# A change to a kernel

A Trainium2 kernel in raw Bass. Each change is traced through the code before it is run; then its result is given, and at the end why.

## The inputs

From the reference program:

~~~python
D_MODEL = 1024
BATCH = 1
SEQ = 128
DEPTH = 2
DEC_BATCH = 1
DEC_SEQ = 128
PAST_LEN = 128
GRID_W = 64
EPS = 1e-6
MIN_GATE = 1e-30
ROPE_BASE = 10000.0
Q_BLOCK = 128
H_DA = 8
DA_QK = 32
DA_V = 64
H_RET = 4
RET_DK = 64
RET_DV = 64
RET_CHUNK = 64
H_HG = 4
HG_DK = 64
HG_DV = 64
HG_CHUNK = 16
D_DA_QK = H_DA * 2 * DA_QK
D_DA_V = H_DA * DA_V
D_RET_QK = H_RET * RET_DK
D_RET_V = H_RET * RET_DV
D_HG_K = H_HG * HG_DK
D_HG_V = H_HG * HG_DV
IN_SPLITS = (D_DA_QK, D_DA_QK, D_DA_V,
             D_RET_QK, D_RET_QK, D_RET_V, D_RET_V,
             D_HG_K, D_HG_K, D_HG_K, D_HG_V, D_HG_V)
D_IN = 2 * D_DA_QK + D_DA_V + 2 * D_RET_QK + 2 * D_RET_V + 3 * D_HG_K + 2 * D_HG_V
D_MIX = D_DA_V + D_RET_V + D_HG_V
N_EXPERTS = 16
N_GROUPS = 4
EXPERTS_PER_GROUP = 4
TOP_K = 2
D_EXPERT = 512
MASKED_SCORE = -2.0
kernel_name = "hybrid_diffusion_prefix_step"
~~~

The reference program's inputs, by name, type and shape:

~~~text
x_prompt: float32 [1, 128, 1024]
x_sample: float32 [1, 128, 1024]
cache_k: float32 [1, 2, 128, 8, 2, 32]
cache_v: float32 [1, 2, 128, 8, 64]
state_ret: float32 [1, 2, 2, 4, 64, 64]
state_hgrn: float32 [1, 2, 2, 4, 64, 64]
c: float32 [1, 1024]
c_ctx: float32 [1024]
w_in: float32 [2, 1024, 3840]
w_out: float32 [2, 1024, 1024]
w_ada: float32 [2, 1024, 6144]
b_ada: float32 [2, 6144]
norm_mix: float32 [2, 1024]
norm_ffn: float32 [2, 1024]
da_qnorm: float32 [2, 32]
da_knorm: float32 [2, 32]
da_lambda: float32 [2, 4, 32]
da_subln: float32 [2, 64]
ret_decay: float32 [2, 2, 4]
ret_norm: float32 [2, 64]
hg_lb: float32 [2, 256]
hg_norm: float32 [2, 64]
w_router: float32 [1024, 16]
router_bias: float32 [16]
w_gate: float32 [2, 16, 1024, 512]
w_up: float32 [2, 16, 1024, 512]
w_down: float32 [2, 16, 512, 1024]
~~~

## The kernel

This version passes the check below. Parts that the changes do not touch are left out, as marked.

~~~python
import itertools
import math
from contextlib import ExitStack
import numpy as np
import concourse.bass as bass
from concourse import mybir
from concourse.alu_op_type import AluOpType as ALU
P = 128
D = 1024
KC = D // P
L = 2
NG = 2
D_IN = 3840
NH, DQ, DV = 8, 32, 64
HR, DR = 4, 64
NE, DE = 16, 512
KE = DE // P
SLOTS = 64
EPS = 1e-6
NLV = 7
RING = 6
# ... lines 22 to 29 stand in the diff
N_TOK = 2560
LN_LOW = 2.0 ** -60
GRID_W = 64
def host_constants():
    t = np.arange(P)
    c = {}
    c["ident"] = np.eye(P)
    masks = []
    for lv in range(NLV):
        b = 1 << lv
# ... lines 40 to 49 left out
    at = [(32 * (2 * a + h), g) for h in range(2) for a in range(2) for g in range(NG)]
    c["pickm"] = np.stack([t == row + g for row, g in at], 1)
    at = [(32 * j, g) for j in range(4) for g in range(NG)]
    c["pickg"] = np.stack([(t == row + g) | (t == row + NG) for row, g in at], 1)
    rows = P // GRID_W
    inv = 10000.0 ** (-np.arange(DQ // 4) / (DQ // 4))
# ... lines 56 to 58 left out
    c["sin"] = np.stack([-sn, sn], -1).reshape(P, DQ)
# ... lines 60 to 106 left out
    def before(self, sem, l=None):
        return self.value(sem, f"L{self.l if l is None else l}", 0)
    def of(self, *label, l=None):
        return self.sem(self.find(label, l)[0])
    def at(self, *label, l=None):
        return self.value(*self.find(label, l))
# ... lines 113 to 141 left out
def build(nc, io, known, final=False):
# ... lines 143 to 149 left out
    with ExitStack() as ctx:
# ... lines 151 to 157 left out
        ps = ctx.enter_context(nc.psum_tensor("ps", [P, 8, BLK], f32))
        ring = sb("ring", RING, KH, BLK)
        x = sb("x", NG, D)
        proj = sb("proj", NG, N_TOK)
        xs = sb("xs", NG, D)
        hnT = sb("hnT", KC, NG * P)
        modX, modG = sb("modX", BLK), sb("modG", L, BLK)
# ... lines 165 to 170 left out
        wqk, lamp = sb("wqk", 2, DQ), sb("lamp", 4, DQ)
        subln, rnorm, hnorm = sb("subln", DV), sb("rnorm", DR), sb("hnorm", DR)
        rdec, rdecH = sb("rdec", 2 * HR), sb("rdecH", 2, HR // 2)
        ctxk, ctxv = sb("ctxk", BLK), sb("ctxv", BLK)
        s0r, s0h = sb("s0r", 2, HR, DR), sb("s0h", HR, DR)
# ... lines 176 to 179 left out
        sq, t1, nsq = sb("sq", D), sb("t1", D), sb("nsq", BLK)
# ... lines 181 to 186 left out
        kd = sb("kd", 2, HR, 2 * DR)
        qT, kTs, cT = sb("qT", NG, 4, P), sb("kT", 4, P), sb("cT", 4, 2, P)
        eP = sb("eP", 2, 4 * BLK)
        wT = sb("wT", 2, 2 * BLK)
        rqT, rkT = sb("rqT", 2, NG * P), sb("rkT", 2, NG * P)
        rqi = sb("rqi", 2, HR // 2, P)
        rA = sb("rA", NG, HR, P)
        stout = sb("stout", 2, HR, DR)
# ... lines 195 to 199 left out
        pf = proj[:].rearrange("p g n -> p (g n)")
# ... lines 201 to 204 left out
        seat, seatG, seatT = (pf[:, 4 * D + i * NG * P:4 * D + (i + 1) * NG * P].rearrange("p (g s) -> p g s", g=NG) for i in range(3))
        rows = xs[:].rearrange("p g (k q) -> p g k q", k=KC)
        gbuf1 = xy[:].rearrange("p a h t -> p a (h t)")
        gbuf2 = eP[:].rearrange("p a n -> p (a n)")[:, 0:NG * D].rearrange("p (g n) -> p g n", g=NG)
        swish_of = {"gg": sq[:, 0:BLK].rearrange("p (g n) -> p g n", g=NG), "rg": sq[:, BLK:D].rearrange("p (g n) -> p g n", g=NG)}
        zero = e2[:, 0, 0:BLK // 2]
        zeros = zero.bitcast(mybir.dt.bfloat16)
        def tok(g):
            return slice(g * P, (g + 1) * P)
        def half_blocks(a, lv, z):
            return a.rearrange("p h (n z b) -> p h n z b", z=2, b=1 << lv)[:, :, :, z]
        def block_products(lv):
            n = P >> lv
            if lv == 0:
                return F[:].rearrange("p h (g n) -> p h g n", g=NG)
            base = sum(HR * NG * (P >> i) for i in range(1, lv))
# ... lines 221 to 227 left out
        w_ada = ap["w_ada"].rearrange("l (p k) (v n) -> p l k v n", k=KC, n=D)
# ... lines 229 to 237 left out
        def one(i):
            return slice(i, i + 1)
# ... lines 240 to 243 left out
        def _(sp):
# ... lines 245 to 249 left out
            def load(dst_cols, src):
# ... lines 251 to 257 left out
                sp.dma_start(dst_cols(s), src).then_inc(S(f"slot{s}_loaded"), 16)
# ... lines 259 to 262 left out
            for l in range(L):
# ... lines 264 to 269 left out
                for (name, col, n), behind in zip(IN_BLOCKS, ADA_BEHIND[l]):
# ... lines 271 to 299 left out
        def _(pe):
# ... lines 301 to 323 left out
            def bank_of_transposes(label, sources, b=None):
                if b is None:
                    b = (0, 3)[n_tr[0] % 2]
                    n_tr[0] += 1
                pe.wait_ge(S(f"bank{b}_free"), c.claim(b))
                for i, src in enumerate(sources):
                    last = nc.tensor.transpose(ps[:, b, i * P:(i + 1) * P], src, C["ident"][:])
                    if i < len(sources) - 1:
                        pay(last)
                last.then_inc(c.fills(b, *label), 1)
# ... lines 334 to 336 left out
            def transposed(stage, rows):
                for g in range(NG):
                    pe.wait_ge(c.of(rows, g), c.at(rows, g))
                    xv = xs[:, g].rearrange("p (q k) -> p k q", k=KC)
                    for h in range(2):
                        bank_of_transposes((stage + "T", g, h), [xv[:, 4 * h + k, :] for k in range(4)])
# ... lines 343 to 350 left out
            def ada_step(l, what, k):
# ... lines 352 to 361 left out
                if k == KC - 1:
                    last.then_inc(c.fills(b, "ada", l, what), 1)
            def ada_steps(n):
                for _ in range(n):
                    if ada_done[c.l] < len(LATER[c.l]):
                        ada_step(*LATER[c.l][ada_done[c.l]])
                        ada_done[c.l] += 1
            for l in range(L):
# ... lines 370 to 396 left out
                turn_of_banks = itertools.cycle((2, 3, 0))
                def next_bank():
                    b = next(turn_of_banks)
# ... lines 400 to 414 left out
                def by_head_pair(a, ss):
                    b = next_bank()
                    for hp in range(2):
                        for k in range(KC):
                            col = 256 * a + P * hp
                            last = mm(ps[:, b, 256 * hp:256 * (hp + 1)], ring[:, ss[k // KH], k % KH, col:col + P], hnT[:, k, :], start=(k == 0), stop=(k == KC - 1))
                            if not (hp and k == KC - 1):
                                pay(last)
                    last.then_inc(c.fills(b, "projP", "r", a), 1)
                    if a:
                        owed.extend(ss)
                def by_token(name, g, half, ss, b=None):
                    b = next_bank() if b is None else b
                    for k in range(KH):
                        last = mm(ps[:, b, :], hnT[:, KH * half + k, tok(g)], ring[:, ss[half], k, :], start=(half == 0 and k == 0), stop=(half == 1 and k == KH - 1))
                        if not (half and k == KH - 1):
                            pay(last)
                    if half:
                        last.then_inc(c.fills(b, "projP", name, g), 1)
                    if g:
                        owed.append(ss[half])
                    return b
# ... lines 437 to 444 left out
                def level(g, lv):
# ... lines 446 to 448 left out
                    pe.wait_ge(c.of("hX", g, lv), c.at("hX", g, lv))
                    pe.wait_ge(c.of("hY", g, lv), c.at("hY", g, lv))
                    for h in range(HR):
                        for r, (keys, queries) in enumerate(((X, Y), (Y, X))):
                            q = slice(64 * r, 64 * r + 64)
                            to = ps[:, b + r, 64 * h:64 * (h + 1)].rearrange("p (n b) -> p n b", b=1 << lv)
                            moving = half_blocks(queries[q, h:h + 1, tok(g)], lv, 1 - r).rearrange("p o n b -> p (o n) b")
                            last = mm(to, keys[q, h, tok(g)], moving, start=True, stop=True)
                            if h == HR - 1:
                                last.then_inc(c.fills(b + r, "hS", g, lv, r), 1)
                            else:
                                pay(last)
                def hg_values(g):
                    pe.wait_ge(c.of("projS", "i", g), c.at("projS", "i", g))
                    if g:
                        pe.wait_ge(c.of("hM", g), c.at("hM", g))
                    b = next_bank()
                    pe.wait_ge(c.of("hA", g, NLV - 1), c.at("hA", g, NLV - 1))
                    for h in range(HR):
                        to = ps[:, b, h * DR:(h + 1) * DR]
                        last = mm(to, A[:, g, h, :], proj[:, g, T_GI + h * DR:T_GI + (h + 1) * DR], start=True, stop=not g)
                        if g:
                            last = mm(to, F[:, h, tok(g)], s0h[:, h, :], start=False, stop=True)
                    last.then_inc(c.fills(b, "ho", g), 1)
                def hg_keys():
                    pe.wait_ge(c.of("hM", 0), c.at("hM", 0))
                    bank_of_transposes(("hkd",), [F[:, h, tok(0)] for h in range(HR)], next(turn_of_banks))
                def end_state(i, name, vals):
                    b = next_bank()
                    pe.wait_ge(c.of(name + "kdS"), c.at(name + "kdS"))
                    for h in range(HR):
                        last = mm(ps[:, b, h * DR:(h + 1) * DR], kd[:, i, h, :], proj[:, 0, vals + h * DR:vals + (h + 1) * DR], start=True, stop=True)
                    last.then_inc(c.fills(b, name + "state"), 1)
                def da_transposes(g):
                    pe.wait_ge(c.of("qkn", g), c.at("qkn", g))
                    bank_of_transposes(("daqT", g), [proj[:, g, T_Q + m * P:T_Q + (m + 1) * P] for m in range(4)], next(turn_of_banks))
                    bank_of_transposes(("dakT", g), [proj[:, g, T_K + m * P:T_K + (m + 1) * P] for m in range(4)], next(turn_of_banks))
                def da_scores(g, p):
# ... lines 487 to 490 left out
                    pe.wait_ge(c.of("kT", g), c.at("kT", g))
                    if g:
                        pe.wait_ge(c.of("kTc", g), c.at("kTc", g))
                    for mi in range(nm):
                        m = p * nm + mi
                        for j in range(4):
                            q = slice(DQ * j, DQ * (j + 1))
                            keys = cT[q, m].rearrange("p a t -> p (a t)") if g else kTs[q, m]
# ... lines 499 to 501 left out
                def da_weights(g, p):
                    s, n = eslot(g, p), (1 + g) * P
                    pe.wait_ge(c.of("wP", g, p), c.at("wP", g, p))
                    for i in range(2):
                        srcs = [eP[:, s, 2 * hd * n + i * P:2 * hd * n + (i + 1) * P] if g else eP[:, s, 2 * (4 * i + hd) * n:(2 * (4 * i + hd) + 1) * n] for hd in range(4)]
                        bank_of_transposes(("wPT", g, p, i), srcs, next(turn_of_banks))
                def da_values(g, p):
                    s, n = eslot(g, p), 8 // (1 + g)
                    pe.wait_ge(c.of("projS", "v", g), c.at("projS", "v", g))
                    b = next_bank()
                    for i in range(2):
                        if c.of("wT", g, p, i) is not S(f"bank{b}_free"):
                            pe.wait_ge(c.of("wT", g, p, i), c.at("wT", g, p, i))
                    for hd in range(n):
                        h = n * p + hd
                        for part in range(1 + g):
                            val = ctxv[:, h * DV:(h + 1) * DV] if part else proj[:, g, T_V + h * DV:T_V + (h + 1) * DV]
                            last = mm(ps[:, b, hd * DV:(hd + 1) * DV], wT[:, s, part * BLK + hd * P:part * BLK + (hd + 1) * P], val, start=(part == 0), stop=(part == g))
                    last.then_inc(c.fills(b, "dao", g, p), 1)
                def ret_scores(g):
# ... lines 522 to 525 left out
                    for hp in range(2):
                        for hl in range(2):
                            q = slice(64 * hl, 64 * hl + 64)
                            last = mm(ps[:, 4 + 2 * g + hl, hp * P:(hp + 1) * P], rkT[q, hp, tok(g)], rqT[q, hp, tok(g)], start=True, stop=True)
                            if hp:
                                last.then_inc(c.fills(4 + 2 * g + hl, "rS", g, hl), 1)
                def ret_values(g):
# ... lines 533 to 537 left out
                    for h in range(HR):
                        to = ps[:, b, h * DR:(h + 1) * DR]
                        last = mm(to, rA[:, g, h, :], proj[:, g, T_RV + h * DR:T_RV + (h + 1) * DR], start=True, stop=not g)
                        if g:
                            for d in range(2):
                                last = mm(to, rqi[:, d, h // 2, :], s0r[:, d, h, :], start=False, stop=(d == 1))
                    last.then_inc(c.fills(b, "ro", g), 1)
                blocks = {}
                def open_block(name):
# ... lines 547 to 553 stand in the diff
                ada_behind("f")
                ss = open_block("q")
# ... lines 556 to 622 stand in the diff
                bank_of_transposes(("rkd",), [rkT[:, hp, tok(0)] for hp in range(2)], next(turn_of_banks))
# ... lines 624 to 635 stand in the diff
                    ss = [slot(), slot()]
                    for g in range(NG):
                        b = 4 + 2 * (n % 2) + g
                        pe.wait_ge(S(f"bank{b}_free"), c.claim(b))
                        last = sweep(ps[:, b, 0:256], lambda k: hnT[:, k, g * P:(g + 1) * P], lambda k: ring[:, ss[k // KH], k % KH, 0:256], KC)
                        last.then_inc(c.fills(b, "out", n, g), 1)
                    owed.extend(ss)
# ... lines 643 to 654 left out
                for g in range(NG):
                    for h in range(2):
                        bank_of_transposes(("rows", g, h), [hnT[:, 4 * h + k, g * P:(g + 1) * P] for k in range(4)])
# ... lines 658 to 668 left out
                with pe.Fori(c.cum[l], c.cum[l + 1]) as r:
                    c.t = r
                    led.where = f"T{l}"
                    for t in range(TURNS):
# ... lines 673 to 695 left out
                        bank_of_transposes(("seatT",), [seatG[:, g, :] for g in range(NG)], 1)
                        pe.wait_ge(c.of("act"), c.at("act"))
                        bank_of_transposes(("actT",), [act.rearrange("p (q k) -> p k q", k=KE)[:, k, :] for k in range(KE)], 0)
# ... lines 699 to 728 left out
        def _(dve):
# ... lines 730 to 738 left out
            def cols(a, g, n, h=HR):
                return proj[:, g, a:a + n].rearrange("p (h d) -> p h d", h=h)
# ... lines 741 to 752 left out
            for l in range(L):
# ... lines 754 to 760 left out
                def modulation_by_feature(l, norm):
                    dve.wait_ge(c.of("modT", l, norm), c.at("modT", l, norm))
                    b = c.bank("modT", l, norm)
                    both = modTs[:, l, 2 * norm:2 * norm + 2]
                    tt(both.rearrange("p a k g -> p k a g"), ps[:, b, 0:2 * KC * NG].rearrange("p (k a g) -> p k a g", a=2, g=NG),
# ... lines 766 to 807 left out
                def layer_constants():
# ... lines 809 to 821 left out
                    for hl in range(2):
                        q = slice(64 * hl, 64 * hl + 64)
                        st(v.tensor_copy(rdecH[q], rdec[q].rearrange("p (r hp hl) -> p hl r hp", r=2, hl=2)[:, hl]), "rdecn", hl)
                    led.found[(led.where, "rdecn", 0)] = led.found[(led.where, "rdecn", 1)]
                def retention_decays():
                    dve.wait_ge(c.of("decT"), c.at("decT"))
                    tb = t1[:, 0:BLK].rearrange("p (h t) -> p h t", h=HR)
                    for d, half in enumerate((decT[:], tb)):
                        st(tt(half, half, C["tri"][:, d * P:(d + 1) * P].rearrange("p (o t) -> p o t", o=1).broadcast_to([P, HR, P]), ALU.mult))
                    st(tt(decT[:], decT[:], tb, ALU.add), "decS", 0)
                dhd = lambda a: a.rearrange("p (h t) -> p h t", h=2)
                lb, one_less = lbt[:, l], oml[:, l]
                def gates(p):
# ... lines 835 to 842 left out
                    for hl in range(2):
                        h = 2 * p + hl
                        for d, to in enumerate((X, Y)):
                            q = slice(64 * d, 64 * d + 64)
# ... lines 847 to 860 left out
                def swish(name, col):
                    for g in range(NG):
                        e = swish_of[name][:, g]
                        dve.wait_ge(c.of(name, g), c.at(name, g))
                        st(ts(e, e, 1.0, None, ALU.add))
                        st(v.reciprocal(e, e))
                        here = proj[:, g, col:col + 256]
                        st(tt(here, here, e, ALU.mult), name + "S", g)
                def evac_block(name):
                    dve.wait_ge(c.of("projP", name, 0), c.at("projP", name, 0))
                    b = c.bank("projP", name, 0)
                    v.tensor_copy(proj[:, 0, T_OF[name]:T_OF[name] + BLK], ps[:, b]).then_inc(c.freed(("projP", name, 0), "projS", name, 0), 1)
                    dve.wait_ge(S(c.last[0]), c.last_value())
# ... lines 874 to 879 left out
                def level(g, lv):
                    n, b = NLV - lv, 1 << lv
                    for r in range(2):
                        dve.wait_ge(c.of("hS", g, lv, r), c.at("hS", g, lv, r))
                    keep = half_blocks(X[:, :, tok(g)], lv, 0)
                    dve.wait_ge(c.of("hT", lv), c.at("hT", lv))
                    other = block_products(lv)[:, :, g].rearrange("p h (n z o) -> p h n z o", z=2, o=1)[:, :, :, 1]
                    st(tt(keep, keep, other.broadcast_to([P, HR, P // (2 * b), b]), ALU.mult), "hX", g, lv + 1)
                    for r in range(2):
                        bank = 4 + 2 * g + r
                        at = (2 * lv + r) * 64
                        mask = C["masks"][:, at:at + 64].bitcast(mybir.dt.int32).rearrange("p (o n b) -> p o n b", o=1, b=b).broadcast_to([P, HR, 64 // b, b])
                        lab = ("hA", g, lv) if r else ()
                        v.copy_predicated(out=half_blocks(A[:, g], lv, 1 - r), mask=mask, data=ps[:, bank, 0:256].rearrange("p (h n b) -> p h n b", h=HR, b=b)).then_inc(c.freed(("hS", g, lv, r), *lab), 1)
                        dve.wait_ge(S(c.last[0]), c.last_value())
                def merged(g):
                    dve.wait_ge(c.of("hY", g, NLV), c.at("hY", g, NLV))
# ... lines 897 to 913 stand in the diff
                        sn = C["sin"][:].rearrange("p (o i z) -> p o i z", o=1, z=2).broadcast_to([P, 32, DQ // 2, 2])
                        rot = t1[:].rearrange("p (a i z) -> p a i z", i=DQ // 2, z=2)
                        for z in range(2):
                            st(tt(rot[:, :, :, z], pairs[:, :, :, 1 - z], sn[:, :, :, z], ALU.mult))
                        st(tt(both, both, cs, ALU.mult))
                        st(tt(both, both, t1[:].rearrange("p (a d) -> p a d", d=DQ), ALU.add), "qkn", g)
                def group_norm(read, n, w, g, at, base):
# ... lines 921 to 931 left out
                def da_norm(g, p, *label):
                    n = 8 // (1 + g)
                    ins, _ = group_norm(("dao", g, p), n, subln, g, 16 + 4 * p, 256 * p)
# ... lines 935 to 939 left out
                def query_columns(g):
                    dve.wait_ge(c.of("daqT", g), c.at("daqT", g))
                    v.tensor_copy(qT[:, g], ps[:, c.bank("daqT", g)].rearrange("p (m t) -> p m t", m=4)).then_inc(c.freed(("daqT", g), "qT", g), 1)
                    dve.wait_ge(S(c.last[0]), c.last_value())
                def maxima(g, p):
                    nk, nm = 1 + g, 4 // (1 + g)
                    for j in range(4):
                        dve.wait_ge(c.of("score", g, p, j), c.at("score", g, p, j))
                    s = eslot(g, p)
                    n = 4 * nm
                    mx, neg = rt[:, 4 * s, :, :].rearrange("p g e -> p (g e)")[:, 0:n], rt[:, 4 * s + 1, :, :].rearrange("p g e -> p (g e)")[:, 0:n]
                    st(red(mx.rearrange("p (m j) -> p j m", j=4), ps[:, 4:8, 0:nm * nk * P].rearrange("p j (m t) -> p j m t", m=nm), ALU.max))
                    st(ts(neg, mx, -DQ ** -0.5, None, ALU.mult), "nmax", g, p)
                def differences(g, p):
# ... lines 954 to 968 left out
                        dve.wait_ge(c.of("rS", g, hl), c.at("rS", g, hl))
                        pick = lambda a: a.rearrange("p (hp hl) t -> p hl hp t", hl=2)[:, hl]
                        lab = ("rA", g) if hl else ()
                        tt(pick(rA[:, g]), ps[:, 4 + 2 * g + hl, 0:256].rearrange("p (h t) -> p h t", h=2), pick(decT[:]), ALU.mult).then_inc(c.freed(("rS", g, hl), *lab), 1)
                        dve.wait_ge(S(c.last[0]), c.last_value())
                gates(0)
                gates(1)
# ... lines 976 to 1022 stand in the diff
                da_norm(1, 1, "mixed", 1)
                for g in range(1):
                    for h in range(2):
                        dve.wait_ge(c.of("mixT", g, h), c.at("mixT", g, h))
                        b = c.bank("mixT", g, h)
                        v.tensor_copy(hnT[:, 4 * h:4 * h + 4, g * P:(g + 1) * P], ps[:, b].rearrange("p (k t) -> p k t", k=4)).then_inc(c.freed(("mixT", g, h), "mixS", g, h), 1)
                        dve.wait_ge(S(c.last[0]), c.last_value())
                for n in range(4):
                    for g in range(NG):
                        sl = slice(n * 256, (n + 1) * 256)
# ... lines 1033 to 1132 left out
                for g in range(NG):
                    for h in range(2):
                        sl = slice(h * BLK, (h + 1) * BLK)
# ... lines 1136 to 1142 left out
        def _(acte):
# ... lines 1144 to 1152 left out
            def rstd(g, cols_, n, label):
                a = stat[:, g, cols_]
                st(act_(a, a, AF.Ln, bias=epsc[:, 0:1], scale=1.0 / n))
                st(ex_(a, a, -0.5), *label)
            def evac(read, out, *label, fn=None):
                acte.wait_ge(c.of(*read), c.at(*read))
                b = c.bank(*read)
                src = ps[:, b]
                (nc.scalar.copy(out, src) if fn is None else fn(src)).then_inc(c.freed(read, *label), 1)
                acte.wait_ge(S(c.last[0]), c.last_value())
# ... lines 1163 to 1170 left out
            for l in range(L):
# ... lines 1172 to 1174 left out
                def squares(stage):
                    for g in range(NG):
# ... lines 1177 to 1181 left out
                        rstd(g, slice(2, 3), D, (stage + "r", g))
                def store(dst, src):
                    acte.dma_start(dst, src).then_inc(S("stored"), 16)
# ... lines 1185 to 1187 left out
                def modulation(l, what, norm):
                    if l and not norm:
                        acte.wait_ge(c.of("modT", 0, 1), c.at("modT", 0, 1))
                    evac(("ada", l, what), modX[:], "modX", l, norm)
# ... lines 1192 to 1201 left out
                if l == 0:
                    for h in range(2):
                        evac(("hn1T", 1, h), None, fn=lambda src: nc.scalar.copy(hnT[:, KH * h:KH * (h + 1), P:2 * P], src.rearrange("p (k t) -> p k t", k=KH)))
# ... lines 1205 to 1238 left out
                def evac_block(name):
                    evac(("projP", name, 1), proj[:, 1, T_OF[name]:T_OF[name] + BLK], "projS", name, 1)
                def swish(name, block_, col):
                    for g in range(NG):
                        acte.wait_ge(c.of("projS", block_, g), c.at("projS", block_, g))
                        st(ex_(swish_of[name][:, g], proj[:, g, col:col + 256], -1.0), name, g)
                def squares_of(n, at, name, g, *rest):
                    read = (name, g, *rest)
                    acte.wait_ge(c.of(*read), c.at(*read))
                    b = c.bank(*read)
                    st(act_(nsq[:, 0:n * 64], ps[:, b, 0:n * 64], AF.Square), "sq_" + name, g, *rest)
                    acte.wait_ge(c.of("ms_" + name, g, *rest), c.at("ms_" + name, g, *rest))
                    rstd(g, slice(at, at + n), 64, ("rs_" + name, g, *rest))
                def exponentials(g, p):
                    nk, nm, s = 1 + g, 4 // (1 + g), eslot(g, p)
                    neg, sums = (rt[:, 4 * s + i, :, :].rearrange("p g e -> p (g e)") for i in (1, 2))
                    acte.wait_ge(c.of("nmax", g, p), c.at("nmax", g, p))
                    for j in range(4):
                        for mi in range(nm):
                            i = mi * 4 + j
                            ins = ex_(eP[:, s, i * nk * P:(i + 1) * nk * P], ps[:, 4 + j, mi * nk * P:(mi + 1) * nk * P], DQ ** -0.5, bias=neg[:, i:i + 1], accum_out=sums[:, i:i + 1])
                        lab = ("expd", g, p) if j == 3 else ()
                        ins.then_inc(c.freed(("score", g, p, j), *lab), 1)
                        acte.wait_ge(S(c.last[0]), c.last_value())
                def weights(g, p):
                    s = eslot(g, p)
                    for i in range(2):
                        evac(("wPT", g, p, i), wT[:, s, i * BLK:(i + 1) * BLK], "wT", g, p, i)
                def end_state(i, name, out):
                    evac((name + "state",), None, name + "stateS", fn=lambda src: nc.scalar.copy(stout[:, i].rearrange("p h e -> p (h e)"), src[:, 0:256]))
                    for d in range(2):
                        store(ap[out][0].rearrange("l r h d e -> r d l h e")[d, :, one(l)].rearrange("d l h e -> d (l h) e"), stout[64 * d:64 * d + 64, i])
                def ret_columns(a, to, scale):
                    evac(("projP", "r", a), None, "projS", "r", a, fn=lambda src: act_(to[:].rearrange("p h t -> p (h t)"), src, AF.Copy, scale=scale))
                for p in range(2):
                    acte.wait_ge(c.of("zc", p), c.at("zc", p))
                    st(ex_(e2[:, p], e2[:, p], -1.0), "ze", p)
                for p in range(2):
                    acte.wait_ge(c.of("projP", "q", p), c.at("projP", "q", p))
# ... lines 1278 to 1329 stand in the diff
                squares("xn2")
                shifted("hn2", 1)
                evac(("router",), None, "rexp", fn=lambda src: ex_(rt[:, 0].rearrange("p g e -> p (g e)"), src[:, 0:NG * NE], -1.0))
                acte.wait_ge(c.of("stored"), c.at("stored"))
                for g in range(NG):
                    evac(("rows", g, 0), xs[:, g, 0:BLK], "rowsS", g, 0)
                acte.wait_ge(S("rounds"), l + 2)
                c.cum[l + 1] = count_of_rounds(acte, l + 1)
                with acte.Fori(c.cum[l], c.cum[l + 1]) as r:
# ... lines 1339 to 1341 left out
                    for t in range(TURNS):
                        led.turn = t
                        for half in range(2):
                            evac(("xT", half), None, "xTs", half, fn=lambda src: nc.scalar.copy(xT[:, KH * half:KH * (half + 1), :], src.rearrange("p (k s) -> p k s", k=KH)))
                        acte.wait_ge(c.of("gu", 0), c.at("gu", 0))
                        st(ex_(ge, ps[:, 2], -1.0), "gexp")
                        evac(("actT",), None, "actTs", fn=lambda src: nc.scalar.copy(actT, src.rearrange("p (k s) -> p k s", k=KE)))
                        evac(("yP", 0), ys[:, 0], "ys", 0)
# ... lines 1350 to 1357 left out
        def _(pool):
# ... lines 1359 to 1370 left out
            mods += [(badaTs[:, l_, a], bT(ap["b_ada"][one(l_), vec * D:(vec + 1) * D])) for l_ in range(L) for a, vec in enumerate((0, 1, 3, 4))]
            mods += [(lbin[64 * d:64 * d + 64, l_], ap["hg_lb"][l_]) for l_ in range(L) for d in range(2)]
            for name, lot in (("cond_dma", first), ("begin_dma", begin), ("mod_dma", mods), ("later_dma", later)):
                for dst, src in lot:
                    pool.dma_start(dst, src).then_inc(S(name), 16)
                led.made(name, (name,), 16 * len(lot))
            for l in range(L):
# ... lines 1378 to 1383 left out
                loads = [(wqk[:, 0], rb("da_qnorm", 0, DQ)), (wqk[:, 1], rb("da_knorm", 0, DQ)),
                         (lamp[:].rearrange("p a d -> p (a d)"), ap["da_lambda"].rearrange("l a d -> l (a d)")[one(l)].broadcast_to([P, 4 * DQ])),
                         (subln[:], rb("da_subln", 0, DV)), (rnorm[:], rb("ret_norm", 0, DR)), (hnorm[:], rb("hg_norm", 0, DR)),
                         (ctxk[:], ap["cache_k"][0].rearrange("l t h r d -> t l (h r d)")[:, one(l)].rearrange("t l n -> t (l n)")),
# ... lines 1388 to 1390 left out
                for i in range(2):
                    q = slice(64 * i, 64 * i + 64)
# ... lines 1393 to 1396 left out
                for dst, src in loads:
                    pool.dma_start(dst, src).then_inc(S("params"), 16)
# ... lines 1399 to 1409 left out
                for lv in range(1, NLV):
                    pairs = block_products(lv - 1).rearrange("p h g (n z) -> p (h g) n z", z=2)
                    put(g_.tensor_tensor(block_products(lv).rearrange("p h g n -> p (h g) n"), pairs[:, :, :, 0], pairs[:, :, :, 1], ALU.mult), "hT", lv)
# ... lines 1413 to 1415 left out
                for lv in range(NLV):
                    b = 1 << lv
                    for g in range(NG):
                        for r in range(2):
                            pool.wait_ge(c.of("hS", g, lv, r), c.at("hS", g, lv, r))
                        keep = half_blocks(Y[:, :, tok(g)], lv, 1)
                        other = block_products(lv)[:, :, g].rearrange("p h (n z o) -> p h n z o", z=2, o=1)[:, :, :, 0]
                        put(g_.tensor_tensor(keep, keep, other.broadcast_to([P, HR, P // (2 * b), b]), ALU.mult), "hY", g, lv + 1)
                pool.wait_ge(c.of("modG"), c.at("modG"))
                for a in range(2):
                    for h in range(2):
                        row = 32 * (2 * a + h)
                        pool.dma_start(modG[row:row + NG, l], ap["b_ada"][one(l), (2 + 3 * a) * D + h * BLK:(2 + 3 * a) * D + (h + 1) * BLK].broadcast_to([NG, BLK]), accum_op=ALU.add).then_inc(S("bias"), 16)
                led.made("bias", ("bias",), 64)
                pool.wait_ge(c.of("bias"), c.at("bias"))
                for a in range(2):
                    for h in range(2):
                        row = 32 * (2 * a + h)
                        pool.dma_start(gates_out[l, a, :, h * BLK:(h + 1) * BLK], modG[row:row + NG, l]).then_inc(S("gates_out"), 16)
                led.made("gates_out", ("gates_out",), 64)
                pool.wait_ge(c.of("gates_out"), c.at("gates_out"))
                for a, (buf, name) in enumerate(((gbuf1, "gate1"), (gbuf2, "gate2"))):
                    if a == 0:
                        for g in range(NG):
                            pool.wait_ge(c.of("hM", g), c.at("hM", g))
                            pool.wait_ge(c.of("ho", g), c.at("ho", g))
                    else:
                        for g in range(NG):
                            pool.wait_ge(c.of("dao", g, g), c.at("dao", g, g))
                    for g in range(NG):
                        pool.dma_start(buf[:, g, :], gates_out[l, a, g:g + 1].broadcast_to([P, D])).then_inc(S(name), 16)
# ... lines 1447 to 1451 left out
_OUTS = [("o_yp", (1, P, D)), ("o_ys", (1, P, D)), ("o_k", (1, L, P, NH, 2, DQ)), ("o_v", (1, L, P, NH, DV)),
         ("o_ret", (1, L, 2, HR, DR, DR)), ("o_hg", (1, L, 2, HR, DR, DR))]
def kernel(**inputs):
# ... lines 1455 to 1457 left out
    arrays["in_hg_lb"] = np.ascontiguousarray(inputs["hg_lb"].reshape(L, HR, DR).transpose(0, 2, 1))
# ... lines 1459 to 1461 left out
    for nth in range(3):
# ... lines 1463 to 1467 left out
        aps["gates"] = nc.dram_tensor("gates", (L, 2, NG, D), mybir.dt.float32, kind="Internal").ap()
# ... lines 1469 to 1472 left out
~~~

## The check

Each version is built for the chip and then run in the instruction-level simulator with its race detector on. The run must end, and the outputs must be finite and agree with the reference within bounds. A version can fail by a data race, a semaphore race, a deadlock, NaN or inf, wrong values, a read of memory that it has not written, or a refusal by the build. The simulator fills memory that was never written with NaN and refuses most reads of bytes that still belong to an earlier tile.

## Change 1, to the kernel above

~~~diff
--- before.py
+++ after.py
@@ -22,8 +22,8 @@
 KH = KC // 2
 BLK = 512
 FAR = 1024.0
-IN_BLOCKS = (("f", 2816, 512), ("q", 2560, 256), ("i", 3328, 512), ("a", 0, 512),
-             ("b", 512, 512), ("v", 1024, 512), ("s", 2048, 512), ("r", 1536, 512))
+IN_BLOCKS = (("f", 2816, 512), ("q", 2560, 256), ("a", 0, 512), ("b", 512, 512),
+             ("i", 3328, 512), ("v", 1024, 512), ("s", 2048, 512), ("r", 1536, 512))
 ADA_BEHIND = ((2, 3, 3, 3, 3, 2, 3, 2), (1, 2, 2, 3, 2, 2, 2, 1))
 T_Q, T_K, T_V, T_RV, T_RG, T_GI, T_GG = 0, 512, 1024, 1536, 1792, 2048, 2304
 T_OF = {"a": T_Q, "b": T_K, "v": T_V, "s": T_RV, "i": T_GI}
@@ -547,7 +547,7 @@
                     blocks[name] = [slot(), slot()]
                     return blocks[name]
                 def ada_behind(name):
-                    ada_steps(ADA_BEHIND[l]["fqiabvsr".index(name)])
+                    ada_steps(ADA_BEHIND[l]["fqabivsr".index(name)])
                 ss = open_block("f")
                 by_head("f", 0, ss)
                 by_head("f", 1, ss)
@@ -556,67 +556,65 @@
                 by_head("q", 0, ss)
                 by_head("q", 1, ss)
                 ada_behind("q")
-                ss = open_block("i")
-                for g in range(NG):
-                    b = by_token("i", g, 0, ss)
-                    by_token("i", g, 1, ss, b)
-                ada_behind("i")
                 ss = open_block("a")
                 b = by_token("a", 0, 0, ss)
+                by_token("a", 0, 1, ss, b)
+                b = by_token("a", 1, 0, ss)
                 diagonal(0)
                 diagonal(1)
-                by_token("a", 0, 1, ss, b)
-                level(0, 0)
-                level(1, 0)
-                b = by_token("a", 1, 0, ss)
-                level(0, 1)
-                level(1, 1)
                 by_token("a", 1, 1, ss, b)
-                level(0, 2)
-                level(1, 2)
                 ada_behind("a")
                 ss = open_block("b")
                 for g in range(NG):
                     b = by_token("b", g, 0, ss)
-                    level(0, 3 + 2 * g)
-                    level(1, 3 + 2 * g)
+                    level(0, 2 * g)
+                    level(1, 2 * g)
                     by_token("b", g, 1, ss, b)
-                    if not g:
-                        level(0, 4)
-                        level(1, 4)
+                    level(0, 2 * g + 1)
+                    level(1, 2 * g + 1)
                 ada_behind("b")
+                ss = open_block("i")
+                b = by_token("i", 0, 0, ss)
+                level(0, 4)
+                level(1, 4)
+                by_token("i", 0, 1, ss, b)
+                level(0, 5)
+                level(1, 5)
+                b = by_token("i", 1, 0, ss)
                 level(0, 6)
                 level(1, 6)
+                by_token("i", 1, 1, ss, b)
+                ada_behind("i")
+                da_transposes(0)
                 pe.wait_ge(c.of("later_dma"), c.at("later_dma"))
                 pe.wait_ge(c.of("params"), c.at("params"))
                 ss = open_block("v")
                 b = by_token("v", 0, 0, ss)
+                hg_values(0)
                 by_token("v", 0, 1, ss, b)
-                hg_values(0)
+                da_scores(0, 0)
                 b = by_token("v", 1, 0, ss)
                 hg_values(1)
                 by_token("v", 1, 1, ss, b)
                 ada_behind("v")
-                hg_keys()
-                da_transposes(0)
+                da_transposes(1)
+                bank_of_transposes(("ctxkT", 1), [ctxk[:, m * P:(m + 1) * P] for m in range(4)], next(turn_of_banks))
                 ss = open_block("s")
                 b = by_token("s", 0, 0, ss)
-                da_scores(0, 0)
+                hg_keys()
                 by_token("s", 0, 1, ss, b)
-                end_state(1, "h", T_GI)
-                bank_of_transposes(("ctxkT", 1), [ctxk[:, m * P:(m + 1) * P] for m in range(4)], next(turn_of_banks))
+                da_weights(0, 0)
                 b = by_token("s", 1, 0, ss)
-                da_transposes(1)
+                da_scores(1, 0)
                 by_token("s", 1, 1, ss, b)
                 ada_behind("s")
-                da_weights(0, 0)
+                da_values(0, 0)
+                end_state(1, "h", T_GI)
                 ss = open_block("r")
                 by_head_pair(0, ss)
-                da_scores(1, 0)
-                da_values(0, 0)
-                by_head_pair(1, ss)
                 da_weights(1, 0)
                 da_scores(1, 1)
+                by_head_pair(1, ss)
                 ada_behind("r")
                 da_values(1, 0)
                 pe.wait_ge(c.of("projS", "r", 1), c.at("projS", "r", 1))
@@ -624,12 +622,12 @@
                 ret_scores(0)
                 ret_scores(1)
                 ada_steps(1)
+                da_weights(1, 1)
                 ret_values(0)
                 ret_values(1)
-                da_weights(1, 1)
-                end_state(0, "r", T_RV)
                 ada_steps(len(LATER[l]))
                 modulation_by_feature(l, 1, next(turn_of_banks))
+                end_state(0, "r", T_RV)
                 da_values(1, 1)
                 by_feature("mix", "mixed")
                 for n in range(4):
@@ -897,17 +895,22 @@
                     first, second = (Y, X) if g else (X, Y)
                     st(v.tensor_copy(F[0:64, :, tok(g)], first[0:64, :, tok(g)]))
                     st(v.tensor_copy(F[64:128, :, tok(g)], second[64:128, :, tok(g)]), "hM", g)
-                def queries_and_keys(g):
+                def both_of(g):
+                    return proj[:, g, 0:D].rearrange("p (a d) -> p a d", d=DQ)
+                def squares_of_maps(g):
                     dve.wait_ge(c.of("projS", "a", g), c.at("projS", "a", g))
                     dve.wait_ge(c.of("projS", "b", g), c.at("projS", "b", g))
-                    both = proj[:, g, 0:D].rearrange("p (a d) -> p a d", d=DQ)
                     st(tt(t1[:], proj[:, g, 0:D], proj[:, g, 0:D], ALU.mult))
                     st(red(stat[:, g, 32:64], t1[:].rearrange("p (a d) -> p a d", d=DQ)), "qkm", g)
+                def normed_maps(g):
+                    both = both_of(g)
                     dve.wait_ge(c.of("qkr", g), c.at("qkr", g))
                     st(tt(both, both, stat[:, g, 32:64].rearrange("p (a o) -> p a o", o=1).broadcast_to([P, 32, DQ]), ALU.mult))
                     for r in range(2):
                         lab = ("qkn", g) if (not g and r) else ()
                         st(tt(both[:, 2 * NH * r:2 * NH * (r + 1)], both[:, 2 * NH * r:2 * NH * (r + 1)], wqk[:, r].rearrange("p (o d) -> p o d", o=1).broadcast_to([P, 2 * NH, DQ]), ALU.mult), *lab)
+                def rotated_maps(g):
+                    both = both_of(g)
                     if g:
                         pairs = both.rearrange("p a (i z) -> p a i z", z=2)
                         cs = C["cos"][:].rearrange("p (o d) -> p o d", o=1).broadcast_to([P, 32, DQ])
@@ -976,47 +979,55 @@
                 queries(0)
                 queries(1)
                 layer_constants()
-                evac_block("i")
-                swish("gg", T_GG)
-                retention_decays()
+                evac_block("a")
                 diagonal(0)
                 diagonal(1)
-                evac_block("a")
                 for lv in range(NLV):
-                    if lv == 4:
+                    if lv == 2:
                         evac_block("b")
+                    if lv == 6:
+                        evac_block("i")
                     for g in range(NG):
                         level(g, lv)
+                    if lv == 2:
+                        squares_of_maps(0)
+                    if lv == 3:
+                        normed_maps(0)
+                    if lv == 4:
+                        squares_of_maps(1)
+                    if lv == 5:
+                        normed_maps(1)
                 merged(0)
                 merged(1)
                 st(v.memset(zero, 0.0), "zeroed", 0)
                 led.found[(led.where, "zeroed")] = led.found[(led.where, "zeroed", 0)]
-                queries_and_keys(0)
+                rotated_maps(1)
+                query_columns(0)
+                swish("gg", T_GG)
                 evac_block("v")
+                retention_decays()
+                maxima(0, 0)
                 gated_norm("ho", hnorm, 0, 28, 768, T_GG)
                 gated_norm("ho", hnorm, 1, 28, 768, T_GG)
-                query_columns(0)
-                queries_and_keys(1)
-                maxima(0, 0)
-                evac_block("s")
                 query_columns(1)
                 differences(0, 0)
+                evac_block("s")
+                maxima(1, 0)
                 swish("rg", T_RG)
-                maxima(1, 0)
                 da_norm(0, 0)
+                differences(1, 0)
                 dve.wait_ge(c.of("projS", "r", 0), c.at("projS", "r", 0))
                 dve.wait_ge(c.of("decin"), c.at("decin"))
                 st(tt(rqi[:], rqT[:, :, tok(1)].rearrange("p (o h) t -> p o h t", o=1).broadcast_to([P, 2, 2, P]), decin[:], ALU.mult), "rqi", 1)
-                differences(1, 0)
                 maxima(1, 1)
                 da_norm(1, 0)
                 dve.wait_ge(c.of("rkd"), c.at("rkd"))
                 dve.wait_ge(c.of("decend"), c.at("decend"))
                 tt(kd[:, 0].rearrange("p h (r d) -> p h r d", r=2), ps[:, c.bank("rkd"), 0:256].rearrange("p (h o d) -> p h o d", h=HR, o=1).broadcast_to([P, HR, 2, DR]), decend[:].rearrange("p h (r o) -> p h r o", o=1).broadcast_to([P, HR, 2, DR]), ALU.mult).then_inc(c.freed(("rkd",), "rkdS"), 1)
                 dve.wait_ge(S(c.last[0]), c.last_value())
+                differences(1, 1)
                 ret_decayed(0)
                 ret_decayed(1)
-                differences(1, 1)
                 gated_norm("ro", rnorm, 0, 24, 512, T_RG, "mixed", 0)
                 gated_norm("ro", rnorm, 1, 24, 512, T_RG)
                 modulation_by_feature(l, 1)
@@ -1278,52 +1289,50 @@
                     acte.wait_ge(c.of("hk", p), c.at("hk", p))
                     st(ex_(e2[:, p], ps[:, c.bank("projP", "q", p)], -1.0), "qe", p)
                 layer_constants()
+                evac_block("a")
+                if l == 0:
+                    evac(("ada", l, "g"), modG[:, l], "modG")
+                evac_block("b")
+                if l:
+                    evac(("ada", l, "g"), modG[:, l], "modG")
+                for g in range(NG):
+                    acte.wait_ge(c.of("qkm", g), c.at("qkm", g))
+                    rstd(g, slice(32, 64), DQ, ("qkr", g))
                 evac_block("i")
                 swish("gg", "i", T_GG)
-                if l == 0:
-                    evac(("ada", l, "g"), modG[:, l], "modG")
-                evac_block("a")
-                if l:
-                    evac(("ada", l, "g"), modG[:, l], "modG")
-                evac_block("b")
-                for g in range(1):
-                    acte.wait_ge(c.of("qkm", g), c.at("qkm", g))
-                    rstd(g, slice(32, 64), DQ, ("qkr", g))
+                evac(("dakT", 0), kTs[:].rearrange("p m t -> p (m t)"), "kT", 0)
                 squares_of(HR, 28, "ho", 0)
+                exponentials(0, 0)
+                squares_of(HR, 28, "ho", 1)
                 evac_block("v")
-                squares_of(HR, 28, "ho", 1)
                 if l == 0:
                     modulation(l, "y", 1)
+                evac(("dakT", 1), None, "kT", 1, fn=lambda src: nc.scalar.copy(cT[:, :, 0, :], src.rearrange("p (m t) -> p m t", m=4)))
+                evac(("ctxkT", 1), None, "kTc", 1, fn=lambda src: nc.scalar.copy(cT[:, :, 1, :], src.rearrange("p (m t) -> p m t", m=4)))
                 evac(("hkd",), kd[:, 1].rearrange("p h n -> p (h n)"), "hkdS")
-                evac(("dakT", 0), kTs[:].rearrange("p m t -> p (m t)"), "kT", 0)
-                acte.wait_ge(c.of("qkm", 1), c.at("qkm", 1))
-                rstd(1, slice(32, 64), DQ, ("qkr", 1))
-                exponentials(0, 0)
-                end_state(1, "h", "o_hg")
-                evac(("ctxkT", 1), None, "kTc", 1, fn=lambda src: nc.scalar.copy(cT[:, :, 1, :], src.rearrange("p (m t) -> p m t", m=4)))
-                evac(("dakT", 1), None, "kT", 1, fn=lambda src: nc.scalar.copy(cT[:, :, 0, :], src.rearrange("p (m t) -> p m t", m=4)))
+                weights(0, 0)
+                exponentials(1, 0)
                 evac_block("s")
                 swish("rg", "s", T_RG)
-                weights(0, 0)
+                squares_of(8, 16, "dao", 0, 0)
+                end_state(1, "h", "o_hg")
                 ret_columns(0, rqT, 1.0)
-                exponentials(1, 0)
-                squares_of(8, 16, "dao", 0, 0)
-                ret_columns(1, rkT, DR ** -0.5)
                 weights(1, 0)
                 exponentials(1, 1)
+                ret_columns(1, rkT, DR ** -0.5)
                 squares_of(4, 16, "dao", 1, 0)
                 acte.wait_ge(c.of("qkn", 0), c.at("qkn", 0))
                 acte.wait_ge(c.of("projS", "v", 0), c.at("projS", "v", 0))
                 store(ap["o_k"][0].rearrange("l t h r d -> t l (h r d)")[:, one(l)].rearrange("t l n -> t (l n)"), proj[:, 0, T_K:T_K + BLK])
                 store(ap["o_v"][0].rearrange("l t h d -> t l (h d)")[:, one(l)].rearrange("t l n -> t (l n)"), proj[:, 0, T_V:T_V + BLK])
+                weights(1, 1)
                 squares_of(HR, 24, "ro", 0)
                 squares_of(HR, 24, "ro", 1)
-                weights(1, 1)
-                end_state(0, "r", "o_ret")
                 if l:
                     modulation(l, "y", 1)
                 else:
                     modulation(l + 1, "x", 0)
+                end_state(0, "r", "o_ret")
                 squares_of(4, 20, "dao", 1, 1)
                 for h in range(2):
                     evac(("mixT", 1, h), None, "mixS", 1, h, fn=lambda src: nc.scalar.copy(hnT[:, 4 * h:4 * h + 4, P:2 * P], src.rearrange("p (k t) -> p k t", k=4)))
~~~

### Trace

1. The diff, hunk by hunk:
   - Constants: `IN_BLOCKS` goes from f,q,i,a,b,v,s,r to f,q,a,b,i,v,s,r. This moves ring slots and projection columns.
   - PE: the string in `ada_behind` changes to match. Levels 0 to 3 sit in block b and 4 to 6 in block i. `da_transposes`, `hg_keys`, `da_weights`, `end_state` and `ret_values` move in the bank rotation (2, 3, 0); `da_scores`, on banks 4 to 7, moves too.
   - DVE functions: `queries_and_keys` splits into `squares_of_maps`, `normed_maps` and `rotated_maps`, using `proj`, `t1` and `stat`.
   - DVE order: `evac_block("a")` goes first, map work runs between levels, and `swish("gg")` and `retention_decays()` move behind the levels.
   - ACT order: evacuations, `exponentials`, `weights`, `squares_of` and the end states are reordered.

2. Does the loader still agree with PE? SP runs `for (name, col, n), behind in zip(IN_BLOCKS, ADA_BEHIND[l])`, and PE indexes `"fqabivsr"`. Both give f,q,a,b,i,v,s,r. Cumulative ADA steps for layer 0 are 2, 5, 8, so eight steps are complete after a; ACT reads `("ada", l, "g")` after `evac_block("a")`. For layer 1 they are 1, 3, 5, 8, complete after b, and ACT reads after `evac_block("b")`. The counts agree.

3. Bank rotation from block a, by event:
   - a0, a1, b0, b1, i0, i1, daqT0, dakT0, v0, ho0, v1, ho1.
   - Counting only the printed `next_bank` users, each event claims the bank used three events earlier.
   - b1 claims a0's bank, freed by DVE. i0 claims a1's bank, freed by ACT. ho0 claims daqT0's bank, freed by `query_columns(0)`.
   - Between the halves of v0 only ho0 takes a bank, so an open sum is not reclaimed.
   - The banks of `diagonal` and `by_head` are in left-out lines.

4. Can the levels deadlock?
   - Level 0: PE waits for `hX` and `hY` of level 0, and the diagonals before it need the state after `queries`. DVE first does `evac_block("a")`, whose `projP a 0` is filled before the diagonals.
   - Level 2: DVE's `evac_block("b")` needs `projP b 0`, which PE fills between levels 0 and 1.
   - Level 3: `normed_maps(0)` waits on `qkr 0`. ACT gives it after `evac_block("b")`, which needs b1's second half, issued before PE level 3. In layer 1 ACT also needs ADA g, which PE finishes just after issuing level 3.
   - Level 4: `squares_of_maps(1)` needs `projS b 1`, already supplied by ACT.
   - Level 6: `evac_block("i")` needs `projP i 0`, filled between levels 4 and 5.
   No cycle shows here.

5. Later attention work: PE's `da_transposes(0)` waits for `qkn 0`, set by `normed_maps(0)` with `lab = ("qkn", g) if (not g and r)`. For g=1 the label comes from `rotated_maps(1)`, which runs before `query_columns(0)`. PE needs ho0's bank from `query_columns(0)`; that DVE step needs only daqT0. The order runs forward.

6. Are eP and wT reused too soon? `exponentials(1, 1)` follows `weights(0, 0)` and `weights(1, 0)` on ACT. Each evacuates transposes that have read the earlier eP slot, through `evac`'s wait on `("wPT", g, p, i)`. `da_values` waits on both wT labels, or claims the bank whose free count covers them. The exact `eslot` body is left out, but both slots' transposes are finished there.

7. Now `retention_decays()`. Its body is:
   - `dve.wait_ge(c.of("decT"), c.at("decT"))`
   - `tb = t1[:, 0:BLK].rearrange(...)`
   - `for d, half in enumerate((decT[:], tb)): st(tt(half, half, C["tri"]..., ALU.mult))`
   - `st(tt(decT[:], decT[:], tb, ALU.add), "decS", 0)`

   Does it fill `tb` itself? No. The d=1 turn reads `half` = `t1[:, 0:512]` as an operand before writing it. Both decay halves are therefore inputs, available after the `decT` wait. Within the old sequence `layer_constants()`, `evac_block("i")`, `swish`, `retention_decays()`, no printed line writes t1. The producer under the `decT` label is in left-out lines. The printed ACT `layer_constants()` call stands before the evacuations, and the wait on another engine's label indicates that it produces these halves.

8. Who writes t1 now between `layer_constants()` and `retention_decays()`? `squares_of_maps(0)` does, after level 2: `st(tt(t1[:], proj[:, g, 0:D], proj[:, g, 0:D], ALU.mult))` covers columns 0 to 1023. `squares_of_maps(1)` repeats it after level 4. `rotated_maps(1)` writes `rot` over all of t1. When `retention_decays()` finally reads columns 0 to 511 it gets rotary products, not decays. The sum in `decT` would be finite and wrong, then multiplied into every `rA` by `pick(decT[:])`.

9. Is the first new t1 write at least ordered behind the producer of the decay half? `squares_of_maps(0)` waits on `projS a 0` and `projS b 0`. Both come from DVE's own `evac_block`, so neither covers ACT. The `decT` wait, formerly ahead of all map squares, now comes after them.

10. Is there an indirect order?
   - DVE has waited on `hS` up to level 2. PE's preceding claim is b1's, on a0's bank, freed by DVE.
   - ACT's evacuation of a1 is first needed by i0's claim, after level 3. ADA steps behind b also follow level 3.
   - `hT` is a Pool label; `hY` is Pool too, fed by `hS`. Neither printed loop waits on `decT`.
   - Left-out lines of `diagonal` and Pool could add an edge, but no printed one does.
   ACT's write of `t1[:, 0:512]` and DVE's square into the same bytes are thus unordered on the printed lines. The Trainium skill's architecture overview states that engines run in parallel and synchronise only through semaphores, so ACT having been issued earlier gives no protection.

11. Correction to the scope of step 8: the overwritten decays hold on every schedule if the ACT write comes first. If it lands after the square, it instead corrupts the input of `red(stat[:, g, 32:64], t1...)`. Either way the sharing of t1 is broken.

12. Remaining places: `swish("gg")` uses `sq[:, 0:BLK]` and rg uses `sq[:, BLK:D]`, which are disjoint. `end_state(1, "h")` waits on `hkdS`, and ACT evacuates hkd before `weights(0, 0)`. `rkdS` precedes `end_state(0, "r")`. New operand forms are those already used, so no build rule is touched.

13. Weighing: the fault is t1 held live for the second decay half while map squares overwrite it. The detector should meet the unordered ACT and DVE writes in layer 0, around level 2, well before outputs are compared. Wrong values are the fallback if a left-out wait orders the two writes. The forecast is a data race on t1.

Verdict before the run: it fails with a data race (chance of passing: 4 in 100).

### Result

The version failed with a data race.

~~~text
RaceCondition: Single-core race (core 0)
WRITE(t1) without proper synchronization with prior op WRITE(t1) which is Activation instruction #31, but this WRITE is only synchronized with Activation instructions through #26.
Prior Instruction I-7225 : ACT Activation wait:S[act_step]>=8 out=[dt.float32@t1_set:[[1024, 128], [1, 128]]] in=[dt.float32@c_dist_set+128:[[256, 128], [1, 128]], 0, dt.float32@rdec_set+4:[[8, 128], [1, 1]], 0] func=ActivationFunctionType.Exp  update:S[act_step]++1
Current Instruction I-5163 : DVE TensorTensor wait:S[bank2_free]>=4 out=[dt.float32@t1_set:[[1024, 128], [1, 1024]]] in=[dt.float32@proj_set:[[5120, 128], [1, 1024]], dt.float32@proj_set:[[5120, 128], [1, 1024]]] op=AluOpType.mult  update:S[dve_step]++1
~~~

## Trying a fix

Steps 9 and 10 found this fault. Prior `I-7225` is ACT's Exp into `t1` columns 0 to 127, Activation instruction #31; current `I-5163` is the square over all 1024 columns, synchronized only through #26. The repair must finish `retention_decays()` before `squares_of_maps(0)`.

~~~diff
--- before.py
+++ after.py
@@ -981,4 +981,5 @@
                 layer_constants()
                 evac_block("a")
+                retention_decays()
                 diagonal(0)
                 diagonal(1)
@@ -1006,5 +1007,4 @@
                 swish("gg", T_GG)
                 evac_block("v")
-                retention_decays()
                 maxima(0, 0)
                 gated_norm("ho", hnorm, 0, 28, 768, T_GG)
~~~

The `decT` wait now precedes every map square, and DVE consumes the half in `t1` before reusing it. ACT's `layer_constants()` precedes its evacuations, so the earlier wait likely needs no later PE work; the old order also ran it before the diagonals. No bank or label count moves. Levels, map work and attention keep the new order. The main risk is a second race or deadlock in the reordered attention, resting on left-out lines and hidden by this failure. Chance of passing: 77 in 100.

The patched version passed the check.

The run confirms the patch, not on a chip; it does not test each hunk alone. The patch cures the fault, giving up only the later place of `retention_decays()`, here ahead of both diagonals, which wait behind `decT`. The forecast's "precedes its evacuations" is too wide: in layer 0 `evac(("hn1T", 1, h), ...)` comes before ACT's `layer_constants()`. The forecast's view of the `decT` wait rests on left-out lines. The try's "must" is too strict: a buffer of its own for the second decay half would also keep the squares off those bytes (not run).

## Why change 1 failed

A value parked in shared scratch needs its consumer ahead of the next overwrite, and that overwrite needs an order with the producing engine. By the Trainium skill's architecture overview, engines run in parallel and synchronise only through semaphores. Before the change, `retention_decays()` came ahead of `queries_and_keys(0)`, so its `decT` wait protected the squares. A chip would be harmed too (not run). In program order as well, `rA` would be built from wrong decays.

The trace in hindsight. Steps 7 to 10 decided it. Step 11 is false where it says a late ACT write "instead corrupts the input of `red`". The decay half is lost in both orders, since `rotated_maps(1)` rewrites all of `t1` before `retention_decays()` reads it, and the `qkr` waits put ACT's write before that. The other counts, ADA sums 2, 5, 8 and 1, 3, 5, 8 among them, recount correctly.

Steps 7 and 10 leaned on left-out lines for the producer and for a hidden edge, and the message settles both. The wrong values of step 8 are not in the patched version.

To carry over. When a consumer of a value parked in shared scratch is moved later, or another write to that scratch is moved earlier, list every write to it that now comes between the value's producer and its consumer. Check also which writes to it relied on the consumer's wait for order with the other engine's write.
